# A change to a kernel

A Trainium2 kernel in raw Bass. Each change is traced through the code before it is run; then its result is given, and at the end why.

## The inputs

From the reference program:

~~~python
D_MODEL = 1024
BATCH = 1
SEQ = 128
DEPTH = 2
DEC_BATCH = 1
DEC_SEQ = 128
PAST_LEN = 128
GRID_W = 64
ROPE_BASE = 10000.0
HEAD_DIM = 64
A_HEADS = 6
A_KV_HEADS = 2
A_GROUP = A_HEADS // A_KV_HEADS
WINDOW = 128
WBLK = 128
B_HEADS = 4
NA_KH = 8
NA_KW = 16
C_HEADS = 6
C_Q_RANK = 256
C_KV_RANK = 128
C_NOPE = 64
C_ROPE = 32
C_V = 64
MIX_W = (A_HEADS + B_HEADS + C_HEADS) * HEAD_DIM
IN_WIDTHS = (A_HEADS * HEAD_DIM, A_KV_HEADS * HEAD_DIM, A_KV_HEADS * HEAD_DIM,
             B_HEADS * HEAD_DIM, B_HEADS * HEAD_DIM, B_HEADS * HEAD_DIM,
             C_Q_RANK, C_KV_RANK, C_ROPE)
IN_COLS = sum(IN_WIDTHS)
HEAD_SCALE = HEAD_DIM ** -0.5
C_SCALE = (C_NOPE + C_ROPE) ** -0.5
QBLK = 128
N_EXPERTS = 64
TOP_K = 6
MOE_GROUPS = 8
MOE_TOPK_GROUPS = 4
D_EXPERT = 256
D_SHARED = 256
ROUTED_SCALE = 2.5
MOE_BLK = 128
NEG = -1e30
EPS = 1e-6
kernel_name = "hybrid_dit_prefix_step"
~~~

The reference program's inputs, by name, type and shape:

~~~text
x_prompt: float32 [1, 128, 1024]
x_sample: float32 [1, 128, 1024]
cache_a_k: float32 [1, 2, 128, 2, 64]
cache_a_v: float32 [1, 2, 128, 2, 64]
cache_b_k: float32 [1, 2, 128, 4, 64]
cache_b_v: float32 [1, 2, 128, 4, 64]
cache_c_kv: float32 [1, 2, 128, 128]
cache_c_krope: float32 [1, 2, 128, 32]
c: float32 [1, 1024]
c_ctx: float32 [1024]
norm1_g: float32 [2, 1024]
norm2_g: float32 [2, 1024]
w_ada: float32 [2, 1024, 6144]
b_ada: float32 [2, 6144]
w_in: float32 [2, 1024, 1824]
a_sink: float32 [2, 6]
b_rpb: float32 [2, 4, 15, 31]
c_q_norm_g: float32 [2, 256]
c_w_uq: float32 [2, 256, 576]
c_kv_norm_g: float32 [2, 128]
c_w_ukv: float32 [2, 128, 768]
w_out: float32 [2, 1024, 1024]
router_w: float32 [2, 1024, 64]
router_bias: float32 [2, 64]
exp_w_gate: float32 [2, 64, 1024, 256]
exp_w_up: float32 [2, 64, 1024, 256]
exp_w_down: float32 [2, 64, 256, 1024]
sh_w_gate: float32 [2, 1024, 256]
sh_w_up: float32 [2, 1024, 256]
sh_w_down: float32 [2, 256, 1024]
final_norm_g: float32 [1024]
~~~

## The kernel

This version passes the check below. Parts that the changes do not touch are left out, as marked.

~~~python
from contextlib import ExitStack
import numpy as np
import concourse.bass as bass
from concourse import mybir
F32 = mybir.dt.float32
BF16 = mybir.dt.bfloat16
I32 = mybir.dt.int32
ALU = mybir.AluOpType
ACT = mybir.ActivationFunctionType
AX = mybir.AxisListType
P = 128
DEPTH, D, T = 2, 1024, 128
KD = D // P
NG = 2
HD, NH = 64, 16
A_H, A_KV, B_H, C_H = 6, 2, 4, 6
A_GROUP = A_H // A_KV
CQ, CKV, CR, CN = 256, 128, 32, 64
CD = CN + CR
WIDTHS = (A_H * HD, A_KV * HD, A_KV * HD, B_H * HD, B_H * HD, B_H * HD, CQ, CKV, CR)
OFF = [sum(WIDTHS[:i]) for i in range(len(WIDTHS) + 1)]
O_QA, O_KA, O_VA, O_QB, O_KB, O_VB, O_CQ, O_CKV, O_KR, IN_COLS = OFF
NZ = IN_COLS // 4
HEAD_SCALE = HD ** -0.5
C_SCALE = CD ** -0.5
GRID_W, NA_KH, NA_KW = 64, 8, 16
ROWS = T // GRID_W
EPS = 1e-6
NEG = -1e30
E, TOP_K, GROUPS, TOP_G, DE = 64, 6, 8, 4, 256
PER = E // GROUPS
ROUTED_SCALE = 2.5
XU = 32
# ... lines 34 to 46 stand in the diff
XP_MAX = XU // 2 + 1
SLOT = 6144
NSLOT = 4
CHUNK = 2048
# ... lines 51 to 57 stand in the diff
    loads = [(part, i, e) for i, (kind, u) in enumerate(ORDER) if u < STATIC for part in PARTS for e in range(FEW[kind])]
    for i, (kind, u) in enumerate(ORDER):
        if i == LOOP:
            loads += [(part, -1, e) for part in PARTS for e in range(2)]
        if u >= STATIC:
            loads += [(part, i, e) for part in PARTS for e in range(FEW[kind])]
    return loads
LOADS = chunk_loads()
AHEAD = sum(1 for part, i, e in LOADS if i >= 0 and ORDER[i][1] < STATIC)
def spent(n):
    part, i, e = LOADS[n]
    return (LOOP - 0.5 if i < 0 else i, PARTS.index(part))
def chunk_places():
    opened = [SPARE_C, SPARE_C + 1] + list(range(6)) + [ATTN_C, ATTN_W_C, MIXED_C] + list(range(6, RCH)) + [HT_C, WIDE_C]
    next_layer = list(range(RCH - SLOT // CHUNK, RCH)) + list(range(RCH - SLOT // CHUNK)) + list(range(RCH, NCH))
    place, before, holds = [], [], {}
    for n in range(len(LOADS)):
# ... lines 75 to 81 stand in the diff
            p = min(range(NCH), key=lambda c: spent(holds[c]))
        place.append(p)
        before.append(holds.get(p))
        holds[p] = n
    return place, before, holds
PLACE_OF, BEFORE, LAST = chunk_places()
LIGHT = min(u for kind, u in ORDER if kind == "Q")
PLACE = list(range(LIGHT)) + list(range(LIGHT + 2, E)) + [LIGHT, LIGHT + 1]
ROUTE = NG * (E + 2 * NU)
KEYT = 3
KH = A_KV + B_H + C_H
PAIRS = A_GROUP + B_H // 2
QSLOTS, KSLOTS = PAIRS + C_H, 1 + B_H // 2 + C_H
TURN = (0, 1, 2, 6, 3, 4, 5, 7, 8, 11, 13, 15, 9, 10, 12, 14)
BW = GRID_W + 2 * (NA_KW - 1)
BB = 6144
RPB_R, RPB_C = 2 * NA_KH - 1, 2 * NA_KW - 1
V_C, V_B, V_N1, V_N2, V_QG, V_ROWS = 0, 16, 64, 72, 80, 82
C_ROT64, C_ROT32, C_MASK, C_ID, C_UP = 0, 64, 96, 224, 352
C_CUM, C_TIE, C_SLOT, C_PART, C_EVEN, C_KEY, C_CAP, C_OVER, C_PLACE, C_COLS = 480, 608, 672, 800, 801, 817, 818, 882, 886, 950
def constants():
    t = np.arange(T)
    row, col = (t // GRID_W).astype(np.float32), (t % GRID_W).astype(np.float32)
    k = np.zeros((P, C_COLS), np.float32)
# ... lines 106 to 123 left out
    k[:E, C_KEY] = np.arange(E)[::-1] + np.where(np.arange(E) < STATIC, 32768, 0)
    cap = np.full(E, SLOTS["Q"])
    cap[AGAIN:] = SLOTS["D"]
    for kind, u in ORDER:
# ... lines 128 to 132 left out
def backbone(nc, I, consts, skew, rows, O):
    y_prompt, y_sample, new_ak, new_av, new_bk, new_bv, new_ckv, new_kr = O
    ctx = ExitStack()
    with ctx:
# ... lines 137 to 156 left out
        wide = sb("wide", [P, NG, D])
# ... lines 158 to 160 left out
        h2 = attn[:, 0:NG * D].rearrange("p (t d) -> p t d", t=NG)
# ... lines 162 to 211 left out
        posu = route_view([NG, NU])
        wu = route_view([NG, NU])
# ... lines 214 to 220 left out
        count_buf, list_buf = attn[:, NG * D + CHUNK:], attn_w[:, CHUNK:]
# ... lines 222 to 243 left out
        ohr = list_view([E], E)
        cap_e = list_view([2], E)
# ... lines 246 to 256 left out
        ysb = moe_view([D])
        sht = moe_view([2, NG * T])
        shift_rows = kt_buf[:, KEYT * KH * T - NG * D:]
        x1g = kt_buf[:, 0:KD * NG * T].rearrange("p (c n) -> p c n", c=KD)
        last_gains = heads[:, 0:D]
        root = rdiag
        row16, row2 = rdiag[0:16, 0, :], rdiag[0:2, 1, :]
        by_expert = ada_sb[0:E, 0:4 * T]
        beyond = rdiag[:].rearrange("p g n -> p (g n)")[0:E, 0:2 * T]
        ps = ctx.enter_context(nc.psum_tensor("ps", [P, 8, 512], F32))
        ident = tbl[:, C_ID:C_ID + P]
# ... lines 268 to 309 left out
        names = ("open_t", "xt_c", "ctanh", "csilu", "half_mm", "half_d", "first_sq", "ada_mm", "ada_c", "ada_t", "ada_add", "win_mm", "mod", "sq", "ssq", "ms", "zl_mm", "rs", "rdiag", "rs_mm",
                 "hn", "ht_d", "ht_a", "z_mm", "z_d", "z_a", "stat_d", "stat_a", "stat_r", "lat_d", "kcq_t",
                 "kcq_c", "qkv_mm", "qc_c", "v_mm", "v_c", "kn_mm", "kn_c", "rope", "qk_t", "qk_d", "qk_a", "s_mm", "nmax", "prob", "norm", "p_t", "pt_c",
                 "pv", "ot_d", "y_mm", "x1", "x1g", "root", "h2_s", "h2", "acc", "row_t", "row_c", "shr_mm", "shr", "logit", "lg", "rtanh",
                 "mask", "pos_mm", "cnt_mm", "key", "key_mm", "ohr", "exp_t", "exp_c", "xid_mm", "unit_mm", "nb", "cum_mm", "inr",
                 "one_t", "oneh", "ext_mm", "plan", "more", "units", "sh_mm",
                 "sh_th", "sh_a", "sh_t", "sht_c", "sel", "sw", "ga", "gb", "xga", "xgb", "gl", "gu", "th", "a",
                 "tt", "sa", "y0", "y1", "ya", "yb", "added", "x2",
                 "htn", "x2_t", "x2_sq", "x2g", "fin_a", "cval")
        S = {n: sem("s_" + n) for n in names}
# ... lines 320 to 325 left out
        def chunk(c):
            if c < RCH:
                return ring_buf[:, c * CHUNK:(c + 1) * CHUNK]
            return (attn[:, NG * D:NG * D + CHUNK], attn_w[:, 0:CHUNK], spare[:, 0:CHUNK], spare[:, CHUNK:2 * CHUNK],
# ... lines 330 to 399 left out
        def copy_set(eng, n, on_act):
# ... lines 401 to 403 left out
            if kind == "kr":
                dst = kt[CN:CD, :, 1 + B_H // 2:, :]
                src = ps[CN:CD, bank, 0:KEYT * T].rearrange("p (i n) -> p i n", i=KEYT).unsqueeze(2)\
                    .to_broadcast([CR, KEYT, C_H, T])
            elif kind == "k":
                dst = kt[:, i, 0:1 + B_H // 2, :]
                src = ps[:, bank, 0:3 * T].rearrange("p (s n) -> p s n", s=3)
            else:
# ... lines 412 to 415 left out
                src = ps[0:d, bank, 0:m * NG * T].rearrange("p (s t n) -> p s t n", s=m, t=NG)
            if on_act:
                eng.activation(dst, src, ACT.Copy, scale=scale).then_inc(S["qk_a"], 1)
            else:
                eng.tensor_scalar(dst, src, scale, None, ALU.mult).then_inc(S["qk_d"], 1)
        @block.sync
        def _(sp):
            sp.dma_start(wide[:, 0, :], I["x_prompt"][0]).then_inc(s_x, 16)
            sp.dma_start(wide[:, 1, :], I["x_sample"][0]).then_inc(s_x, 16)
            for ent in opening:
# ... lines 426 to 429 left out
                if ent[0] == "split":
                    _, h, part = ent
                    k0, k1 = SPLIT_K[part]
                    for s in range(2):
                        o = s * D + h * 512
                        sp.dma_start(split_of(h, part)[:, :, s, :], I["w_ada"][0, k0 * P:k1 * P, o:o + 512]
                                     .rearrange("(k p) n -> p k n", p=P)).then_inc(s_open[ent], 16)
                elif ent[0] == "row":
                    sp.dma_start(rows_of(0, 0)[:, 0, :], I["w_in"][0][0:P, :]).then_inc(s_open[ent], 16)
                elif ent == ("in", 0):
# ... lines 440 to 451 left out
            def attention_loads(l):
                for dst, src in ((cache_ckv, I["cache_c_kv"][0, l]),
# ... lines 454 to 460 left out
                    sp.dma_start(dst, src).then_inc(s_small, 16)
# ... lines 462 to 468 left out
            for l in range(DEPTH):
                w_in, w_out = I["w_in"][l], I["w_out"][l]
                es = entries[l]
                for i, ent in enumerate(es):
# ... lines 473 to 484 left out
                    if i >= NSLOT:
# ... lines 486 to 488 left out
                        elif before[0] == "in":
                            sp.wait_ge(S["win_mm"], NWIN * l + before[1] + 1)
                        elif before == ("opening", 2):
                            sp.wait_ge(S["half_mm"], 3)
                        elif before == ("opening", 3):
# ... lines 494 to 503 left out
                    elif ent[0] == "in":
# ... lines 505 to 507 left out
                    elif ent[0] == "out":
                        k0 = 4 * ent[1]
                        sp.dma_start(dst[:, 0:4 * D].rearrange("p (k n) -> p k n", k=4),
# ... lines 511 to 536 left out
                for n in range(AHEAD):
# ... lines 538 to 553 left out
                    load(part, ORDER[i][1] + e, chunk_of(l, n), s_chunk[chunk_of(l, n)])
# ... lines 555 to 560 left out
                for i, (kind, u) in enumerate(ORDER):
# ... lines 562 to 576 left out
                    if u < STATIC:
# ... lines 578 to 614 left out
        def _(pool):
            def bias_table(l):
                for h in range(B_H):
                    for r in range(3):
# ... lines 619 to 621 left out
                        src = I["b_rpb"][l, h, rr:rr + 1, :].to_broadcast([GRID_W, RPB_C])
                        pool.dma_start(out, src).then_inc(s_skew, 16)
# ... lines 624 to 640 left out
            for l in range(DEPTH):
# ... lines 642 to 650 left out
                for r in range(ROWS):
                    for c in range(ROWS):
                        rr = c - r + ROWS - 1
                        src = bass.AP(skew.tensor, skew.offset + rr * BB + NA_KW - 1,
                                      [[BW, GRID_W], [3 * BB, B_H], [1, GRID_W]])
                        pool.dma_start(bias_b[r * GRID_W:(r + 1) * GRID_W, :, c * GRID_W:(c + 1) * GRID_W],
                                       src).then_inc(s_bias, 16)
# ... lines 658 to 671 left out
                pool.dma_start(shift_rows, rows[0:1, :].to_broadcast([P, NG * D])).then_inc(s_shift, 16)
# ... lines 673 to 675 left out
            pool.dma_start(last_gains, I["final_norm_g"].rearrange("(o n) -> o n", o=1).to_broadcast([P, D]))\
# ... lines 677 to 680 left out
        def _(pe):
# ... lines 682 to 689 left out
            pe.transpose(ps[:, 6, 0:V_B], vec_rows[0:V_B, 0, :], ident[0:V_B, 0:V_B]).then_inc(S["open_t"], 1)
            pe.wait_ge(s_x, 32)
            for h in range(2):
                for c in range(4 * h, 4 * h + 4):
                    for t in range(NG):
                        last = pe.transpose(xview[:, c, t * T:(t + 1) * T], wide[:, t, c * P:(c + 1) * P], ident)
# ... lines 696 to 698 left out
            for l in range(DEPTH):
                last = pe.transpose(ps[:, 4, l * P:l * P + V_ROWS], vec_rows[:, l, :], ident[0:V_ROWS, 0:V_ROWS])
# ... lines 701 to 733 left out
            def ada_turn(n):
                pe.wait_ge(S["ada_c"], n + (2 if n >= ada_first[1] else 1))
                for j in range(4):
                    last = pe.transpose(ps[:, 7, j * P:(j + 1) * P], ada_sb[:, j * P:(j + 1) * P], ident)
# ... lines 738 to 747 left out
            def split_turn(h):
                pe.wait_ge(S["half_d"], 2 * h + 1)
                for j in (2 * h, 2 * h + 1):
                    last = pe.transpose(ps[:, 6, j * P:(j + 1) * P], ada_sb[:, j * P:(j + 1) * P], ident)
# ... lines 752 to 777 left out
            pe.wait_ge(S["hn"], 1)
# ... lines 779 to 796 left out
            for l in range(DEPTH):
# ... lines 798 to 804 left out
                for i in range(NWIN):
# ... lines 806 to 811 left out
                    for k in range(*WIN_K[i]):
# ... lines 813 to 818 left out
                        for t, n in order:
                            if l and (k, t, n) == (0, 1, 3):
                                pe.wait_ge(S["ada_c"], ada_first[l] + 1)
                            if (k, t, n) == (0, 1, 0):
                                pe.wait_ge(S["hn"], 2 * l + 1)
                            last = in_product(l, i, k, t, n)
                            if k == KD - 1:
                                if (t, n) == (1, 3):
                                    last.then_inc(S["zl_mm"], 1)
                                elif n == 2:
# ... lines 829 to 834 left out
                for t in range(NG):
                    for c in range(2):
                        last = pe.transpose(ps[:, 0, (2 * c + t) * T:(2 * c + t + 1) * T],
                                            z[:, t, O_CQ + c * P:O_CQ + (c + 1) * P], ident)
                last.then_inc(S["kcq_t"], 1)
                pe.wait_ge(s_small, 16 * 8 * (l + 1))
                for i in range(KEYT):
                    src = cache_ckv if i == 2 else z[:, i, O_CKV:O_KR]
                    last = pe.transpose(ps[:, 1, i * T:(i + 1) * T], src, ident)
# ... lines 844 to 869 left out
                def head_set(n):
# ... lines 871 to 874 left out
                    elif n == 3:
                        pe.wait_ge(S["qc_c"], 2 * l + 2)
                    elif n < 6:
                        pe.wait_ge(S["v_c"], 3 * l + n - 3)
                    elif n % 2 == 0:
# ... lines 880 to 882 left out
                    if kind == "kr":
                        for i in range(KEYT):
                            src = cache[:, 768 + CKV - CN:928] if i == 2 else z[:, i, O_KR - CN:IN_COLS]
                            last = pe.transpose(ps[0:CD, bank, i * T:(i + 1) * T], src, ident)
                    elif kind == "k":
                        for s in range(1 + B_H // 2):
                            last = pe.transpose(ps[:, bank, s * T:(s + 1) * T], key_pair(s, i), ident)
                    elif kind == "q":
                        for a in range(i, min(i + 2, PAIRS)):
                            for t in range(NG):
                                o = ((a - i) * NG + t) * T
                                last = pe.transpose(ps[:, bank, o:o + T], pair_of(a, t), ident)
                    else:
                        for h in range(i, i + 2):
                            for t in range(NG):
                                o = ((h - i) * NG + t) * T
                                last = pe.transpose(ps[0:CD, bank, o:o + T], qc[:, t, h, :], ident)
# ... lines 900 to 925 left out
                def probs_by_key(n):
                    pe.wait_ge(S["norm"], NSG * l + n + 1)
                    for j in range(4):
                        last = pe.transpose(ps[:, P_BANK[n % 2], j * T:(j + 1) * T], pr[:, n % 2, j * T:(j + 1) * T], ident)
# ... lines 930 to 946 left out
                def shift_row():
                    pe.transpose(ps[0:16, 6, 0:P], modl[:, l, 24:24 + KD, :].rearrange("p c g -> p (c g)"), ident)
# ... lines 949 to 952 left out
                def out_product(c, k0, k1):
                    for k in range(k0, k1):
                        w = ring[:, slots[l][("out", k // 4)], (k % 4) * D + c * P:(k % 4) * D + (c + 1) * P]
# ... lines 956 to 1016 left out
                for t in range(NG):
                    for c in range(KD):
                        pe.matmul(ps[:, 2 + 2 * t + c // 4, (c % 4) * P:(c % 4 + 1) * P], x1g[:, c, t * T:(t + 1) * T],
                                  ident, start=(c % 4 == 0), stop=False, is_transpose=True, skip_group_check=True)
                pe.wait_ge(s_shift, 32 * (l + 1))
                for t in range(NG):
                    pe.wait_ge(S["root"], 2 * l + t + 1)
                    for h in range(2):
                        last = pe.matmul(ps[:, 2 + 2 * t + h, :], root[:, t, :],
                                         shift_rows.rearrange("p (c g n) -> p g c n", c=KD, g=NG)[:, t, 4 * h:4 * h + 4, :],
                                         start=False, stop=True, skip_group_check=True)
                    last.then_inc(S["h2_s"], 1)
                pe.wait_ge(S["mask"], l + 1)
                pe.matmul(ps[:, 6, 0:E], tbl[:, C_UP:C_UP + P], mask[:, 0, :], start=True, stop=True)
                pe.matmul(ps[:, 6, E:2 * E], tbl[:, C_UP:C_UP + P], mask[:, 1, :], start=True, stop=False)
                pe.matmul(ps[:, 6, E:2 * E], ones[:], mask[:, 0, :], start=False, stop=True)\
                    .then_inc(S["pos_mm"], 1)
                for i in range(NG):
                    last = pe.matmul(ps[0:E, 7, 0:2], mask[:, i, :], ones[:, 0:2], start=(i == 0), stop=(i == 1))
                last.then_inc(S["cnt_mm"], 1)
                def order_experts():
                    pe.wait_ge(S["key"], l + 1)
                    pe.matmul(ps[0:E, 7, 64:128], ones[0:E, 0:E], kdiag[:], start=True, stop=True)\
                        .then_inc(S["key_mm"], 1)
                def list_experts():
                    pe.wait_ge(S["ohr"], l + 1)
                    pe.matmul(ps[0:1, 7, 128:128 + E], tbl[0:E, C_PART:C_PART + 1], ohr[:], start=True, stop=True)\
                        .then_inc(S["xid_mm"], 1)
# ... lines 1045 to 1056 stand in the diff
                    pe.wait_ge(s_shared, 48 * l + 48)
                    pe.wait_ge(S["htn"], l + 1)
                    for k in range(KD):
                        last = pe.matmul(ps[:, 7, :], ht[:, k, t * T:(t + 1) * T], sh_gate_up[:, :, k, :],
                                         start=(k == 0), stop=(k == KD - 1))
                    last.then_inc(S["sh_mm"], 1)
                def shared_by_feature():
                    for c in range(2):
                        last = pe.transpose(ps[:, 7, c * T:(c + 1) * T], act_[:, 1, c * P:(c + 1) * P], ident)
                    last.then_inc(S["sh_t"], 1)
                def shared_down():
                    pe.wait_ge(S["sht_c"], 2 * l + 2)
                    for c in range(KD):
                        for k in range(2):
                            last = pe.matmul(xview[:, c, :], sh_down[:, k, c * P:(c + 1) * P], sht[:, k, :],
                                             start=False, stop=(k == 1), skip_group_check=True)
                def count_units():
                    pe.wait_ge(S["nb"], l + 1)
                    pe.matmul(ps[0:XU, 7, 128:128 + 2 * E], nbb[:, 0:XU], tbl[0:E, C_CUM:C_CUM + 2 * E],
                              start=True, stop=True).then_inc(S["cum_mm"], 1)
                def units_by_expert():
                    pe.wait_ge(S["inr"], l + 1)
                    pe.transpose(ps[0:E, 7, 0:XU], inr[:], ident[0:XU, 0:XU]).then_inc(S["one_t"], 1)
                    pe.matmul(ps[:, 7, 64:64 + 2 * XU], ones[0:XU, :], diag[:], start=True, stop=True)\
                        .then_inc(S["one_t"], 1)
                def slots_beyond():
                    pe.wait_ge(S["oneh"], l + 1)
                    for i in range(4):
                        src = beyond[:, i * T:(i + 1) * T] if i < 2 else by_expert[:, i * T:(i + 1) * T]
                        last = pe.matmul(ps[:, 7, 256 + i * XU:256 + (i + 1) * XU], src, oneh[:], start=True, stop=True)
# ... lines 1087 to 1098 left out
                def step(J, kind, i, extra=None, end=False):
# ... lines 1100 to 1106 left out
                            pe.wait_ge(s_xload[part], (extra + 1) * 32)
                    def add(b, of, signal=False):
                        pe.wait_ge(S["ya" if b == 0 else "yb"], of)
                        for c in range(4 * b, 4 * b + 4):
                            last = pe.matmul(xview[:, c, :], ysb[:, c * P:(c + 1) * P], sa[:, 0:NG * T],
                                             start=(i == 1 and c % 2 == 0), stop=True, skip_group_check=True)
                            if signal and c % 2 == 1:
                                last.then_inc(S["added"], 1)
                    def add_step_before():
                        add(0, J)
                        add(1, J)
                    pe.wait_ge(S["xga"], J + 1)
                    if i:
                        pe.wait_ge(S["xgb"], J + 1)
                    for part, signal, b in (("gate", "gl", 6), ("up", "gu", 7)):
                        if end and b == 7:
                            add_step_before()
                            for _ in range(WARM_LAST):
                                pe.matmul(ps[:, 7, :], ident, tbl[:, 0:512], start=True, stop=True)
                        wait_for(part)
                        for t in range(NG):
                            if b == 7 and i == SHARED[t]:
                                pe.wait_ge(S["sh_a"], 2 * l + t + 1)
                            if b == 7 and i == SHARED[t] + 1:
# ... lines 1131 to 1136 stand in the diff
                            pe.wait_ge(S["oneh"], l + 1)
                        if b == 7 and i == PLAN + 3:
                            pe.wait_ge(S["more"], l + 1)
                        for k in range(KD):
                            if k == 4 and b == 6 and i == 0:
                                pe.wait_ge(S["xgb"], J + 1)
                            for e in range(FEW[kind]):
                                last = pe.matmul(ps[w * e:w * (e + 1), b, 0:DE], xg[:, k, w * e:w * (e + 1)],
                                                 half_of(chunk_of(l, load_of(part, i, e)))[:, k, :],
                                                 start=(k == 0), stop=(k == KD - 1))
                        last.then_inc(S[signal], 1)
                    if i and not end:
                        add_step_before()
                    if i == SHARED[2]:
                        shared_down()
                    if not end:
                        g = gather(J + 1)
                        next(g)
                        next(g)
                    pe.wait_ge(S["sw"], J + 1)
                    pe.wait_ge(S["a"], J + 1)
                    for t in range(NG):
                        pe.transpose(ps[:, 7, t * T:(t + 1) * T], pickw[:, t, :], ident)
# ... lines 1160 to 1165 stand in the diff
                    if end:
                        pe.wait_ge(s_last, 16 * FEW[kind] * (l + 1))
                    else:
                        wait_for("down")
                    for b in range(2):
                        if not end:
                            pe.wait_ge(S["xga" if b == 0 else "xgb"], J + 2)
                        if end and b == 1:
                            wait_for("down")
                        for k in range(2):
                            for e in range(FEW[kind]):
                                last = pe.matmul(ps[w * e:w * (e + 1), 4 + b, :],
                                                 sa[:, 256 + k * P + w * e:256 + k * P + w * (e + 1)],
# ... lines 1179 to 1207 stand in the diff
                    step(done + i, ORDER[i][0], i)
                again = pe.value_load(xpairs[0:1, 0:1], min_val=1, max_val=XP_MAX)
                with pe.Fori(0, again) as x:
                    step(x + (done + LOOP), "D", -1, x + xdone)
                done, xdone = again + done, again + xdone
                for i in range(LOOP, STEPS):
                    step(done + i, ORDER[i][0], i, end=(i == STEPS - 1))
                done = done + STEPS
            for i in range(4):
                pe.wait_ge(S["x2"], 4 * (DEPTH - 1) + i + 1)
                for t in range(NG):
                    for c in (2 * i, 2 * i + 1):
                        last = pe.transpose(ps[:, 4 + 2 * t + c // 4, (c % 4) * P:(c % 4 + 1) * P],
                                            xt[:, c, t * T:(t + 1) * T], ident)
                last.then_inc(S["x2_t"], 1)
        @block.scalar
        def _(act):
            own = [0]
            def then(ins):
                own[0] += 1
                ins.then_inc(s_act, 1)
                act.wait_ge(s_act, own[0])
            def squares(stream, at):
                for i in range(4):
                    act.wait_ge(stream, at + i + 1)
                    act.activation(wide[:].rearrange("p a b -> p (a b)")[:, i * 512:(i + 1) * 512],
                                   xt[:].rearrange("p a b -> p (a b)")[:, i * 512:(i + 1) * 512],
                                   ACT.Square).then_inc(S["sq"], 1)
            act.dma_start(ident, consts[:, C_ID:C_ID + P]).then_inc(s_const, 16)
# ... lines 1237 to 1244 left out
            for t in range(NG):
                act.activation(ht[:].rearrange("p a b -> p (a b)")[:, t * D:(t + 1) * D], wide[:, t, :], ACT.Square,
                               accum_out=st[:, t:t + 1]).then_inc(S["first_sq"], 1)
            act.wait_ge(S["open_t"], X_TURNED + 1)
            act.activation(xt[:, 4:8, :], xview[:, 4:8, :], ACT.Copy).then_inc(S["xt_c"], 1)
# ... lines 1250 to 1253 left out
            for l in range(DEPTH):
# ... lines 1255 to 1257 left out
                act.wait_ge(S["hn"], 2 * l + 1)
# ... lines 1259 to 1271 left out
                for t in range(NG):
                    act.wait_ge(S["z_mm"] if t == 0 else S["win_mm"], l + 1 if t == 0 else NWIN * (l + 1))
                    act.activation(z[:, t, NZ:2 * NZ], ps[:, 4 * t + 1, 0:NZ], ACT.Copy).then_inc(S["z_a"], 1)
                act.wait_ge(S["lat_d"], l + 1)
                for t in range(NG):
                    act.activation(z[:, t, 3 * NZ:O_CQ], ps[:, 4 * t + 3, 0:O_CQ - 3 * NZ], ACT.Copy)
                    act.activation(z[:, t, O_KR:IN_COLS], ps[:, 4 * t + 3, O_KR - 3 * NZ:NZ], ACT.Copy)\
                        .then_inc(S["z_a"], 1)
                act.wait_ge(S["kcq_t"], 2 * l + 2)
                act.activation(ckvt[:].rearrange("p a b -> p (a b)"), ps[:, 1, 0:KEYT * T], ACT.Copy)\
                    .then_inc(S["kcq_c"], 1)
                for c in range(C_H):
                    act.wait_ge(S["kn_mm"], C_H // 2 * l + c // 2 + 1)
                    o = CN * (c % 2)
                    act.activation(kt[0:CN, :, 1 + B_H // 2 + c, :],
                                   ps[o:o + CN, 2 + c // 2, 0:KEYT * T].rearrange("p (i n) -> p i n", i=KEYT), ACT.Copy)\
# ... lines 1288 to 1304 left out
                def key_copy(n):
# ... lines 1306 to 1308 left out
                    act.activation(pt[:, n % 2, :], ps[:, P_BANK[n % 2], :], ACT.Copy).then_inc(S["pt_c"], 1)
                probs(0)
                for n in range(NSG):
                    if n + 1 < NSG:
                        probs(n + 1)
                    if n == 0:
                        act.wait_ge(S["row_t"], l + 1)
                        act.activation(row16, ps[0:16, 6, 0:P], ACT.Copy)
                        for g in range(NG):
                            last = act.activation(row2[:, g * E:(g + 1) * E], ps[0:NG, 6, P:P + E], ACT.Copy,
                                                  scale=ident[0:NG, g:g + 1])
# ... lines 1320 to 1329 left out
                for t in range(NG):
                    act.activation(root[:, t, :], ident, ACT.Copy, scale=root_c[:, t:t + 1]).then_inc(S["root"], 1)
                act.wait_ge(s_out, 96 * (l + 1))
                for t in range(NG):
                    act.wait_ge(S["h2_s"], 2 * l + t + 1)
                    act.activation(h2[:, t, :].rearrange("p (b c a) -> p c a b", b=KD, c=KD),
                                   ps[:, 2 + 2 * t:4 + 2 * t, :].rearrange("p h (c a b) -> p (h c) a b", c=KD // 2, b=KD),
                                   ACT.Copy, scale=rs[:, t:t + 1]).then_inc(S["h2"], 1)
                def copy_second(G):
                    act.wait_ge(S["gb"], G + 1)
                    act.activation(xg[:, 4:8, :].rearrange("p a b -> p (a b)"), ps[:, 5, :], ACT.Copy)\
                        .then_inc(S["xgb"], 1)
                def step(J, shared=None, end=False):
                    act.wait_ge(S["gl"], J + 1)
                    if shared is not None:
                        act.wait_ge(S["sh_a"], 2 * l + shared + 1)
                    act.activation(th[:], ps[:, 6, 0:DE], ACT.Tanh, scale=0.5).then_inc(S["th"], 1)
                    act.wait_ge(S["tt"], J + 1)
                    act.activation(sa[:], ps[:, 7, :], ACT.Copy).then_inc(S["sa"], 1)
                    if not end:
                        copy_second(J + 1)
                    if shared is not None:
                        act.wait_ge(S["sh_t"], 2 * l + shared + 1)
                        act.activation(sht[:, :, shared * T:(shared + 1) * T],
                                       ps[:, 7, 0:2 * T].rearrange("p (c n) -> p c n", c=2), ACT.Copy)\
# ... lines 1355 to 1362 stand in the diff
                    act.activation(th[:], ps[:, 7, 0:DE], ACT.Tanh, scale=0.5).then_inc(S["sh_th"], 1)
                with act.Fori(0, SHARED[0]) as r:
                    step(r + done)
                for i in range(SHARED[0], LOOP):
                    if i in SHARED[0:2]:
                        shared_tanh(SHARED.index(i))
                        step(done + i, shared=SHARED.index(i))
                    else:
                        step(done + i)
                act.wait_ge(S["more"], l + 1)
                again = act.value_load(xpairs[0:1, 0:1], min_val=1, max_val=XP_MAX)
                with act.Fori(0, again) as x:
                    step(x + (done + LOOP))
                done = again + done
                with act.Fori(LOOP, STEPS - 1) as r:
                    step(r + done)
                step(done + (STEPS - 1), end=True)
                done = done + STEPS
            for h in range(2):
                act.wait_ge(S["x2_t"], 2 * h + 2)
                for t in range(NG):
                    act.activation(ht[:, 4 * h + 2 * t:4 * h + 2 * t + 2, :].rearrange("p a b -> p (a b)"),
                                   ps[:, 4 + 2 * t + h, :], ACT.Square, accum_out=parts[:, t, h:h + 1])                        .then_inc(S["x2_sq"], 1)
            act.wait_ge(S["rs"], 2 * DEPTH + 1)
            for h in range(2):
                act.wait_ge(S["x2g"], 2 * h + 2)
                act.activation(wide[:, 1, h * 512:(h + 1) * 512], wide[:, 1, h * 512:(h + 1) * 512], ACT.Copy,
                               scale=rs[:, 1:2]).then_inc(S["fin_a"], 1)
        @block.vector
        def _(dve):
# ... lines 1393 to 1397 left out
            def mean_square(n, b):
                dve.wait_ge(S["ssq"], n - 1)
                dve.tensor_scalar(ms[:], ps[:, b, 0:4].rearrange("p (g c) -> p g c", g=NG)[:, :, 0], 1.0 / D, EPS,
                                  ALU.mult, ALU.add).then_inc(S["ms"], 1)
            def diagonals(n):
                dve.wait_ge(S["rs"], n)
                for g in range(NG):
                    last = dve.tensor_scalar(rdiag[:, g, :], ident, rs[:, g:g + 1], None, ALU.mult)
# ... lines 1406 to 1423 left out
            dve.tensor_scalar(ms[:], st[:, 0:NG], 1.0 / D, EPS, ALU.mult, ALU.add).then_inc(S["ms"], 1)
# ... lines 1425 to 1432 left out
            normed(4, KD, 5).then_inc(S["hn"], 1)
# ... lines 1434 to 1450 left out
            dve.wait_ge(S["hn"], 1)
# ... lines 1452 to 1475 left out
            for l in range(DEPTH):
                mod, cols = modl[:, l], colsl[:, l]
                if l:
# ... lines 1479 to 1485 left out
                    normed(4, KD, 5).then_inc(S["hn"], 1)
                    dve.wait_ge(S["ada_mm"], 3 * ada_first[l] + 1)
                    dve.tensor_copy(ada_sb[:], ps[:, 7, :]).then_inc(S["ada_c"], 1)
                    dve.wait_ge(S["hn"], 2 * l + 1)
# ... lines 1490 to 1527 left out
                def rotate(x, at, width, heads, signal=None):
# ... lines 1529 to 1535 left out
                    dve.tensor_tensor(x[:, :, 0, :], tmp[0], tmp[1], ALU.subtract)
# ... lines 1537 to 1688 left out
                then(dve.tensor_copy(posu[:, :, 0:STATIC], pos1[:, :, 0:STATIC]))
                def choose(kind, u):
                    few, w = FEW[kind], SLOTS[kind]
                    at = posu[:, :, bass.ds(u, few)] if not isinstance(u, int) else posu[:, :, u:u + few]
# ... lines 1693 to 1697 left out
                def weigh(kind, u, G):
                    few, w = FEW[kind], SLOTS[kind]
                    at = wu[:, :, bass.ds(u, few)] if not isinstance(u, int) else wu[:, :, u:u + few]
                    dve.wait_ge(S["sel"], G + 1)
                    dve.tensor_tensor(pickw[:].rearrange("p t (e s) -> p t e s", e=few),
                                      pick[:].rearrange("p t (e s) -> p t e s", e=few),
                                      at.unsqueeze(3).to_broadcast([P, NG, few, w]), ALU.mult).then_inc(S["sw"], 1)
                choose(*ORDER[0])
                then(dve.reciprocal(wsum[:], wsum[:]))
                for t in range(NG):
                    last = dve.tensor_scalar(we[:, t, :], repl[:, t, :], wsum[:, t:t + 1], 0.5 * ROUTED_SCALE,
                                             ALU.mult, ALU.mult)
                then(last)
                dve.wait_ge(S["cnt_mm"], l + 1)
                dve.tensor_copy(key[:, 2:3], ps[0:E, 7, 0:1])
                then(dve.tensor_scalar(key[:, 0:1], ps[0:E, 7, 0:1], float(E), tbl[0:E, C_KEY:C_KEY + 1],
                                       ALU.mult, ALU.add))
                dve.tensor_scalar(kdiag[:], ident[0:E, 0:E], key[:, 0:1], None, ALU.mult).then_inc(S["key"], 1)
                dve.tensor_copy(wu[:, :, 0:STATIC], we[:, :, 0:STATIC])
                dve.wait_ge(S["key_mm"], l + 1)
                then(dve.tensor_scalar(cmpk[:], ps[0:E, 7, 64:128], key[:, 0:1], None, ALU.is_gt))
                then(dve.tensor_reduce(place[:, 0:1], cmpk[:], AX.X, ALU.add))
                then(dve.tensor_scalar(place[:, 1:2], place[:, 0:1], 1.0, None, ALU.add))
                dve.tensor_scalar(ohr[:], tbl[0:E, C_PLACE:C_PLACE + E], place[:, 1:2], None, ALU.is_equal)\
                    .then_inc(S["ohr"], 1)
                def copy_first(G):
                    dve.wait_ge(S["ga"], G + 1)
                    dve.tensor_copy(xg[:, 0:4, :].rearrange("p a b -> p (a b)"), ps[:, 4, :]).then_inc(S["xga"], 1)
                copy_first(done)
# ... lines 1727 to 1736 stand in the diff
                then(dve.tensor_tensor(cap_e[:, 1:2], key[:, 2:3], cap_e[:, 0:1], ALU.subtract))
# ... lines 1738 to 1746 stand in the diff
                    number = tbl[0:XU, C_PART:C_PART + 1]
                    dve.tensor_scalar(fin[:], cum[:, 0:E], number, None, ALU.is_le)
                    dve.tensor_scalar(inr[:], cum[:, E:2 * E], number, None, ALU.is_le)
                    then(dve.tensor_scalar(ns[:], cum[:, E:2 * E], -1.0, number, ALU.mult, ALU.add))
                    then(dve.tensor_tensor(inr[:], inr[:], fin[:], ALU.subtract))
                    then(dve.tensor_tensor(ns[:], ns[:], inr[:], ALU.mult))
                    dve.tensor_reduce(uv[:, 0:1], ns[:], AX.X, ALU.add)
                    then(dve.tensor_reduce(uv[:, 1:2], fin[:], AX.X, ALU.add))
                    dve.tensor_scalar(uv[:, 2:3], uv[:, 0:1], float(SLOTS["D"]), None, ALU.mult)
                    then(dve.tensor_scalar(uv[:, 3:4], uv[:, 1:2], float(E - 1), None, ALU.min))
                    dve.tensor_scalar(diag[:, 0:XU], ident[0:XU, 0:XU], uv[:, 2:3], None, ALU.mult)
                    dve.tensor_scalar(diag[:, XU:2 * XU], ident[0:XU, 0:XU], uv[:, 3:4], None, ALU.mult)\
                        .then_inc(S["inr"], 1)
                def units_by_expert():
                    then(dve.tensor_scalar(fin[0:1, 0:16], tbl[0:1, C_EVEN:C_EVEN + 16], cum[0:1, E - 1:E], None,
                                           ALU.is_lt))
                    then(dve.tensor_reduce(xcount[:, 0:1], fin[0:1, 0:16], AX.X, ALU.add))
                    dve.tensor_scalar(xpairs, xcount[:, 0:1], 1.0, None, ALU.add)
                    dve.wait_ge(S["one_t"], 2 * l + 2)
                    dve.tensor_copy(urow[:], ps[:, 7, 64:64 + 2 * XU])
                    dve.tensor_copy(oneh[:], ps[0:E, 7, 0:XU]).then_inc(S["oneh"], 1)
                def slots_beyond():
                    dve.wait_ge(S["ext_mm"], l + 1)
                    dve.wait_ge(S["oneh"], l + 1)
                    for t in range(NG):
                        dve.tensor_tensor(posu[:, t, E:E + XU], ps[:, 7, 256 + t * XU:256 + (t + 1) * XU],
                                          urow[:, 0:XU], ALU.subtract)
                        dve.tensor_copy(wu[:, t, E:E + XU], ps[:, 7, 256 + (2 + t) * XU:256 + (3 + t) * XU])
                    dve.memset(posu[:, :, E + XU:NU], 0.0)
                    dve.memset(wu[:, :, E + XU:NU], 0.0)
                    dve.tensor_copy(xexp[:, E:E + XU], urow[0:1, XU:2 * XU]).then_inc(S["more"], 1)
                def step(J, i, kind=None, u=None):
                    if kind is not None:
                        dve.wait_ge(S["gb"], J + 1)
                        dve.wait_ge(S["sw"], J + 1)
                        choose(kind, u)
                    dve.wait_ge(S["th"], J + 1)
                    dve.scalar_tensor_tensor(a1[:], th[:], 1.0, ps[:, 6, 0:DE], ALU.add, ALU.mult).then_inc(S["cval"], 1)
                    dve.wait_ge(S["cval"], J + 1)
                    dve.wait_ge(S["gu"], J + 1)
                    dve.tensor_tensor(act_[:, 0, :], a1[:], ps[:, 7, 0:DE], ALU.mult).then_inc(S["a"], 1)
                    if kind is not None:
                        copy_first(J + 1)
# ... lines 1790 to 1797 stand in the diff
                        units_by_expert()
# ... lines 1799 to 1805 stand in the diff
                        dve.wait_ge(S["hn"], 2 * l + 2)
                        shape(range(KD), gs2, 24, mod).then_inc(S["htn"], 1)
                for i, (kind, u) in enumerate(ORDER[1:LOOP] + (("D", AGAIN),)):
                    if i in SHARED[0:2]:
                        shared_act(SHARED.index(i))
                    step(done + i, i, kind, u)
                again = dve.value_load(xpairs[0:1, 0:1], min_val=1, max_val=XP_MAX)
                after = bass.ds(2 * again + AGAIN, FEW["D"])
                first = slice(ORDER[LOOP][1], ORDER[LOOP][1] + FEW["D"])
                dve.tensor_copy(posu[:, :, after], posu[:, :, first])
                then(dve.tensor_copy(wu[:, :, after], wu[:, :, first]))
                with dve.Fori(0, again) as x:
                    step(x + (done + LOOP), -1, "D", 2 * x + (AGAIN + 2))
                done = again + done
                for i in range(LOOP, STEPS - 1):
                    step(done + i, i, *ORDER[i + 1])
                step(done + (STEPS - 1), STEPS - 1)
                done = done + STEPS
                for c in range(KD):
                    if c % 2 == 0:
                        dve.wait_ge(S["added"], 4 * l + c // 2 + 1)
                    for g in range(NG):
                        last = dve.scalar_tensor_tensor(xt[:, c, g * T:(g + 1) * T], xview[:, c, g * T:(g + 1) * T],
                                                        mod[:, 40 + c, g:g + 1], xt[:, c, g * T:(g + 1) * T],
# ... lines 1830 to 1843 left out
            dve.tensor_scalar(ms[:], ms[:], 1.0 / D, EPS, ALU.mult, ALU.add).then_inc(S["ms"], 1)
# ... lines 1845 to 1854 left out
_OUTS = [(1, T, D), (1, T, D), (1, DEPTH, T, A_KV, HD), (1, DEPTH, T, A_KV, HD), (1, DEPTH, T, B_H, HD),
         (1, DEPTH, T, B_H, HD), (1, DEPTH, T, CKV), (1, DEPTH, T, CR)]
def kernel(**inputs):
# ... lines 1858 to 1867 left out
    skew = nc.dram_tensor("skew", (B_H, 3, BB), F32, kind="Internal").ap()
    outs = [nc.dram_tensor(f"out_{i}", s, F32, kind="ExternalOutput").ap() for i, s in enumerate(_OUTS)]
    rows = nc.dram_tensor("rows", (1, NG * D), F32, kind="Internal").ap()
# ... lines 1871 to 1873 left out
~~~

## The check

Each version is built for the chip and then run in the instruction-level simulator with its race detector on. The run must end, and the outputs must be finite and agree with the reference within bounds. A version can fail by a data race, a semaphore race, a deadlock, NaN or inf, wrong values, a read of memory that it has not written, or a refusal by the build. The simulator fills memory that was never written with NaN and refuses most reads of bytes that still belong to an earlier tile.

## Change 1, to the kernel above

~~~diff
--- before.py
+++ after.py
@@ -34,13 +34,14 @@
 NU = E + XU + 2
 FEW = {"S": 1, "D": 2, "Q": 4}
 SLOTS = {"S": 128, "D": 64, "Q": 32}
-ORDER = (("D", 0), ("Q", 18), ("D", 2), ("Q", 22), ("D", 4), ("Q", 26), ("D", 8), ("Q", 30), ("Q", 34), ("Q", 38), ("D", 10),
-         ("Q", 42), ("D", 12), ("S", 6), ("Q", 46), ("Q", 50), ("S", 7), ("D", 14), ("Q", 54), ("D", 16), ("Q", 58))
+ORDER = (("D", 0), ("D", 2), ("Q", 18), ("D", 4), ("Q", 22), ("Q", 26), ("D", 8), ("Q", 30), ("S", 6), ("Q", 34),
+         ("D", 10), ("Q", 38), ("Q", 42), ("D", 12), ("S", 7), ("Q", 46), ("D", 14), ("Q", 50), ("Q", 54), ("D", 16), ("Q", 58))
 STEPS = len(ORDER)
 LOOP = 10
-SHARED = (6, 8, 9)
+SHARED = (7, 8, 9)
+NORM = 5
 PLAN = 2
-WARM_LAST = 5
+WARM_LAST = 3
 DOWN_LOAD = 5
 STATIC = 6
 AGAIN = sum(FEW[kind] for kind, u in ORDER)
@@ -51,7 +52,8 @@
 RCH = NSLOT * SLOT // CHUNK
 NCH = RCH + 5
 ONCE = 2
-LONG_SPENT = 9
+LONG_SPENT = 13
+LAST_ROUNDS = 4
 ATTN_C, ATTN_W_C, SPARE_C, MIXED_C, HT_C, WIDE_C = RCH, RCH + 1, RCH + 2, RCH + 4, NCH, NCH + 1
 PARTS = ("gate", "up", "down")
 def chunk_loads():
@@ -75,7 +77,7 @@
         turn = (len(LOADS) - 1 - n) // NCH
         if n < NCH + ONCE:
             p = opened[n]
-        elif turn < 2:
+        elif turn < LAST_ROUNDS:
             unused = [c for c in range(NCH) if holds[c] < len(LOADS) - (turn + 1) * NCH]
             p = min((c for c in unused if holds[c] <= n - LONG_SPENT), key=next_layer.index)
         else:
@@ -1045,12 +1047,12 @@
                 def slots_by_expert():
                     for i in range(4):
                         src = (pos1 if i < 2 else we)[:, i % 2, :]
-                        last = pe.transpose(ps[0:E, 0, i * T:(i + 1) * T], src, ident)
+                        last = pe.transpose(ps[0:E, 6, i * T:(i + 1) * T], src, ident)
                     last.then_inc(S["exp_t"], 1)
                 def slots_by_unit():
                     pe.wait_ge(S["exp_c"], l + 1)
                     for i in range(4):
-                        last = pe.matmul(ps[:, 1, i * E:(i + 1) * E], by_expert[:, i * T:(i + 1) * T], ohr[:],
+                        last = pe.matmul(ps[:, 7, i * E:(i + 1) * E], by_expert[:, i * T:(i + 1) * T], ohr[:],
                                          start=True, stop=True)
                     last.then_inc(S["unit_mm"], 1)
                 def shared_gate_up(t):
@@ -1131,6 +1133,8 @@
                                 pe.wait_ge(S["sht_c"], 2 * l + t + 1)
                         if b == 7 and i == 0:
                             pe.wait_ge(S["plan"], l + 1)
+                        if b == 7 and i == 1:
+                            pe.wait_ge(S["units"], l + 1)
                         if b == 7 and i == PLAN + 1:
                             pe.wait_ge(S["inr"], l + 1)
                         if b == 7 and i == PLAN + 2:
@@ -1160,6 +1164,8 @@
                     for c in range(2):
                         last = pe.transpose(ps[:, 7, 256 + c * P:256 + (c + 1) * P], act_[:, 0, c:DE:2], ident)
                     last.then_inc(S["tt"], 1)
+                    if i == 0:
+                        slots_by_expert()
                     if not end:
                         next(g)
                     pe.wait_ge(S["sa"], J + 1)
@@ -1179,29 +1185,27 @@
                                                  down_of(chunk_of(l, load_of("down", i, e)))[:, k, b * 512:(b + 1) * 512],
                                                  start=(k == 0), stop=(k == 1))
                         last.then_inc(S["y0" if b == 0 else "y1"], 1)
+                        if b == 0 and i == 0:
+                            slots_by_unit()
                         if b == 0 and i == PLAN:
                             count_units()
                         if b == 0 and i == PLAN + 1:
                             units_by_expert()
                         if b == 0 and i == PLAN + 2:
                             slots_beyond()
-                        if b == 0 and i == SHARED[0] - 1:
+                        if b == 0 and i == NORM:
                             spread(2 * l + 2, 7)
                         if b == 0 and i in SHARED[0:2]:
                             shared_by_feature()
                         if end:
                             add(b, J + 1, signal=True)
-                    if i == 0:
-                        pe.wait_ge(S["units"], l + 1)
                 pe.wait_ge(S["h2"], 2 * l + 2)
                 g = gather(done)
                 next(g)
                 next(g)
                 order_experts()
-                slots_by_expert()
                 next(g)
                 list_experts()
-                slots_by_unit()
                 for i in range(LOOP):
                     if i in SHARED[0:2]:
                         shared_gate_up(SHARED.index(i))
@@ -1355,8 +1359,6 @@
                             .then_inc(S["sht_c"], 1)
                     act.wait_ge(S["y1"], J + 1)
                     act.activation(ysb[:, 512:1024], ps[:, 5, :], ACT.Copy).then_inc(S["yb"], 1)
-                act.wait_ge(S["exp_t"], l + 1)
-                act.activation(by_expert[:], ps[0:E, 0, :], ACT.Copy).then_inc(S["exp_c"], 1)
                 copy_second(done)
                 def shared_tanh(t):
                     act.wait_ge(S["sh_mm"], 2 * l + t + 1)
@@ -1727,10 +1729,6 @@
                 dve.wait_ge(S["xid_mm"], l + 1)
                 dve.tensor_copy(xexp[:, 0:E], ps[0:1, 7, 128:128 + E]).then_inc(S["plan"], 1)
                 weigh(*ORDER[0], done)
-                dve.wait_ge(S["unit_mm"], l + 1)
-                units = ps[:, 1, 0:4 * E].rearrange("p (i u) -> p i u", i=4)
-                dve.tensor_copy(posu[:, :, STATIC:E], units[:, 0:NG, STATIC:E])
-                dve.tensor_copy(wu[:, :, STATIC:E], units[:, NG:2 * NG, STATIC:E]).then_inc(S["units"], 1)
                 dve.wait_ge(S["ohr"], l + 1)
                 then(dve.tensor_tensor(cmpk[:], ohr[:], tbl[0:E, C_CAP:C_CAP + E], ALU.mult))
                 then(dve.tensor_reduce(cap_e[:, 0:1], cmpk[:], AX.X, ALU.add))
@@ -1738,9 +1736,17 @@
                 then(dve.tensor_scalar(cnt[:], tbl[0:E, C_OVER:C_OVER + 4], cap_e[:, 1:2], None, ALU.is_lt))
                 then(dve.tensor_reduce(key[:, 1:2], cnt[:], AX.X, ALU.add))
                 dve.tensor_scalar(nbb[:], ones[0:E, :], key[:, 1:2], None, ALU.mult).then_inc(S["nb"], 1)
-                dve.wait_ge(S["exp_c"], l + 1)
-                dve.tensor_scalar(beyond[:], by_expert[:, 0:2 * T], cap_e[:, 0:1], None, ALU.subtract)
-                dve.wait_ge(S["units"], l + 1)
+                def slots_by_expert():
+                    dve.wait_ge(S["exp_t"], l + 1)
+                    dve.tensor_copy(by_expert[:], ps[0:E, 6, :]).then_inc(S["exp_c"], 1)
+                def slots_by_unit():
+                    dve.wait_ge(S["unit_mm"], l + 1)
+                    units = ps[:, 7, 0:4 * E].rearrange("p (i u) -> p i u", i=4)
+                    dve.tensor_copy(posu[:, :, STATIC:E], units[:, 0:NG, STATIC:E])
+                    dve.tensor_copy(wu[:, :, STATIC:E], units[:, NG:2 * NG, STATIC:E]).then_inc(S["units"], 1)
+                    dve.wait_ge(S["exp_c"], l + 1)
+                    dve.tensor_scalar(beyond[:], by_expert[:, 0:2 * T], cap_e[:, 0:1], None, ALU.subtract)
+                    dve.wait_ge(S["units"], l + 1)
                 def count_units():
                     dve.wait_ge(S["cum_mm"], l + 1)
                     then(dve.tensor_copy(cum[:], ps[0:XU, 7, 128:128 + 2 * E]))
@@ -1790,8 +1796,12 @@
                     dve.wait_ge(S["tt"], J + 1)
                     if kind is not None:
                         weigh(kind, u, J + 1)
+                    if i == 0:
+                        slots_by_expert()
                     dve.wait_ge(S["y0"], J + 1)
                     dve.tensor_copy(ysb[:, 0:512], ps[:, 4, :]).then_inc(S["ya"], 1)
+                    if i == 0:
+                        slots_by_unit()
                     if i == PLAN:
                         count_units()
                     if i == PLAN + 1:
@@ -1799,7 +1809,7 @@
                     if i == PLAN + 2:
                         slots_beyond()
                         diagonals(2 * l + 2)
-                    if i == SHARED[0] - 1:
+                    if i == NORM:
                         dve.wait_ge(S["rs_mm"], 2 * l + 2)
                         normed(0, 4, 7)
                         normed(4, KD, 7).then_inc(S["hn"], 1)
~~~

### Trace

1. The hunks in order.
 - Constants: `ORDER` is permuted, `SHARED` goes from (6, 8, 9) to (7, 8, 9), `NORM = 5` is new, `WARM_LAST` goes from 5 to 3.
 - Chunk plan: `LONG_SPENT` goes from 9 to 13, and `LAST_ROUNDS = 4` replaces 2.
 - PE helpers: `slots_by_expert` moves from bank 0 to bank 6, `slots_by_unit` from bank 1 to bank 7.
 - PE step: a `units` wait before the up product of i = 1; both helpers are now called inside step 0; `spread` is keyed to `NORM`; the trailing `units` wait and the two early calls go.
 - ACT: the `by_expert` copy that incremented `exp_c` goes.
 - DVE: the copy to `by_expert`, the `units` copies and `beyond` move into step 0; the norm block is keyed to `NORM`.

2. Is `ORDER` still the same set? It holds eight D (0, 2, 4, 8, 10, 12, 14, 16), S 6 and 7, and eleven Q (18 to 58). `AGAIN` = 16 + 2 + 44 = 62, and E = 64 leaves the pair 62, 63 for the loop. `STATIC` = 6 covers D 0, 2, 4. The set matches, and `LIGHT` stays 18.

3. Can the chunk plan's `min` meet an empty sequence, which would stop the build? RCH = 12, NCH = 17, and `opened` has 2+6+3+6+2 = 19 entries, equal to NCH + ONCE. `LOADS` has 3·62 + 6 = 192 entries. `turn < 4` begins at n = 124. The 17 chunks then hold loads 107 to 123; a tie in `spent`, which picks the lowest chunk, only changes which chunk holds which. The filter `holds[c] <= n - LONG_SPENT` admits about 5 + k chunks at the k-th pick, of which k are used. At n = 141 the holds are exactly 124 to 140, the limit is 128, and five are eligible; the same holds for the later rounds. Some chunk always remains.

4. Can a load wait on a step that needs that load? In the last rounds the previous holder is at least 13 loads back. One part of a step takes at most four loads, so the holder's group ends by about n-10, before n. No cycle appears there. The wait lines in the sync block are left out.

5. Are positions and weights written before DVE reads them? At i = 0, `choose` and `weigh` take `ORDER[1]` = ("D", 2), within `0:STATIC`, which `posu[:, :, 0:STATIC]` and `wu[:, :, 0:STATIC]` have filled. At i = 1 the next unit is ("Q", 18), and step 0's `slots_by_unit` ends on `dve.wait_ge(S["units"], l + 1)` after both copies. Closed by that wait.

6. Is bank 6 free when PE transposes into it in step 0? The gate product's readers are ACT's tanh and DVE's `a1`. PE has passed `pe.wait_ge(S["a"], J + 1)`, and `a` follows both, since DVE waits `th` and `cval`. The next writer is the gate of step 1; before it PE's `slots_by_unit` waits `exp_c`, incremented by DVE's copy out of bank 6. Both ends are closed.

7. Is bank 7 free for `slots_by_unit` in step 0? ACT's `sa` copy was its last reader, and `pe.wait_ge(S["sa"], J + 1)` precedes the down product. The next writer is the up product of step 1, now behind `pe.wait_ge(S["units"], l + 1)`. The result is 4·64 = 256 columns, inside the bank. DVE reads PSUM and writes SBUF, which is legal. Closed.

8. Does the moved handshake deadlock? PE emits `tt`, then the transposes with `exp_t`, then the third `next(g)`, the `sa` wait, and the first down half with `y0`. DVE waits `tt`, weighs, waits `exp_t`, increments `exp_c`, then waits `y0`, copies, and waits `unit_mm`. PE reaches `unit_mm` after `exp_c`. No circle among the printed lines. `beyond` is written after `exp_c`; its reader waits on `oneh`, a later DVE increment. Fine.

9. `NORM` = 5 equals the old `SHARED[0] - 1`, so `spread` into bank 7 and `htn` stay at step 5. `shared_gate_up(0)` now comes at i = 7, after `htn`. Fine.

10. `SHARED` now places the two shared halves in neighbouring steps 7 and 8. Who orders bank 7 between them? In step 7, after the first down half, PE runs `shared_by_feature()`, which transposes into `ps[:, 7, c * T:(c + 1) * T]`, columns 0 to 255, and increments `sh_t`. ACT in step 7 does `act.wait_ge(S["sh_t"], 2 * l + shared + 1)`, then reads `ps[:, 7, 0:2 * T]` into `sht`, incrementing `sht_c`.
 The PE loop for i = 8 begins `if i in SHARED[0:2]: shared_gate_up(SHARED.index(i))`, before `step`. Its first write is `pe.matmul(ps[:, 7, :], ...)`, all 512 columns.

11. Which waits lie on PE between the transposes of step 7 and that write? The second down half waits on `xgb` at J + 2. ACT makes that increment in `copy_second(J + 1)`, which precedes the `sht` copy in its queue, so it says nothing of the copy. Then `shared_gate_up(1)` waits on `s_shared` at 48·l + 48 and on `htn` at l + 1; both were already met for t = 0. Neither is raised by ACT after the copy.

12. Does the `sht_c` wait help? It stands in step at `if b == 7 and i == SHARED[t] + 1:` with `2 * l + t + 1`. For t = 0 that is i = 8, in the up product, which PE issues after `shared_gate_up(1)`. Under (6, 8, 9) it fell in step 7, before the second shared product of step 8. ACT's `yb`, incremented after the copy, is next waited on for J + 1 in step 8's `add_step_before`, also too late. `shared_gate_up` and the loop around it are fully printed, so no left-out line stands between.

13. Could queue order cover it? PE and ACT are separate streams, and the Trainium skill's architecture overview says engines synchronize only through semaphores. ACT has only the `sht` copy left to do after `sh_t`, while PE has the second down half; that is timing, not an order. The PSUM page of the Trainium skill adds that a TensorE write and a ScalarE read on one bank and quadrant at once collide. The same bytes are also read and overwritten with no ordering, in both layers.

14. The remaining reuse is sound: `shared_down` waits `sht_c` at 2l + 2, and step 9's up product waits for t = 1. No shared product precedes step 9.

15. Weighing: the build plan, the moved handshake and the static reads all close. The open fault is the unordered pair on bank 7, ACT's `sht` copy of step 7 against PE's shared gate-up of step 8. It holds on every schedule, since no semaphore joins the two. The race detector is expected to report it in layer 0, ahead of any wrong value.

Verdict before the run: it fails with a data race (chance of passing: 5 in 100).

### Result

The version failed with a data race.

~~~text
PsumBankConflict: PSUM bank conflict (core 0): PE WRITE(ps) and the earlier DVE READ(ps) both use PSUM bank 7, partitions 0-31, and nothing orders them: the earlier instruction is DVE instruction #307 and engine PE is only synchronized with DVE instructions through #303.
Prior Instruction I-10184 : DVE TensorTensor out=[dt.float32@ht_set+1024:[[2048, 128], [1, 1024]]] in=[dt.float32@xt_set+1024:[[2048, 128], [1, 1024]], dt.float32@ps_set+3840:[[4096, 128], [0, 4], [1, 256]]] op=AluOpType.mult  update:S[s_hn]++1
Current Instruction I-4227 :  PE Matmult wait:S[s_chunk12]>=64 out=[dt.float32@ps_set+3584:[[4096, 64], [1, 256]]] in=[dt.float32@ring_set+18432:[[24576, 128], [1, 256]], dt.float32@kt_buf_set+512:[[4608, 128], [1, 64]]] start_tensor_calc=True stop_tensor_calc=False tile_size=(128, 64) tile_position=(0, 0) 
~~~

## Trying a fix

The earlier instruction is a DVE read at `ps` offset 3840 = 7·512 + 256, raising `s_hn`: `normed(4, KD, 7)` of step 5. The current one is a PE write at 3584 with 64 output partitions: the up product of step 6, `("D", 8)`. PE is synchronized with DVE only through #303, before #307. With `SHARED[0]` at 6, `shared_gate_up(0)` and its `htn` wait preceded step 6. `SHARED = (7, 8, 9)` moved it behind that step while `NORM` stayed 5, so step 9 of the trace was wrong. PE needs an `hn` wait before that write. Placed at `NORM + 1`, it keeps both constants. The same slip, found in trace steps 10 to 13, needs an `sht_c` wait before the second shared product.

~~~diff
--- before.py
+++ after.py
@@ -1057,4 +1057,6 @@
                     last.then_inc(S["unit_mm"], 1)
                 def shared_gate_up(t):
+                    if t:
+                        pe.wait_ge(S["sht_c"], 2 * l + t)
                     pe.wait_ge(s_shared, 48 * l + 48)
                     pe.wait_ge(S["htn"], l + 1)
@@ -1134,4 +1136,6 @@
                         if b == 7 and i == 0:
                             pe.wait_ge(S["plan"], l + 1)
+                        if b == 7 and i == NORM + 1:
+                            pe.wait_ge(S["hn"], 2 * l + 2)
                         if b == 7 and i == 1:
                             pe.wait_ge(S["units"], l + 1)
~~~

`hn` reaches 2l+2 only after both step 5 reads, and DVE needs only step 5's `rs_mm`, which PE issues earlier. `sht_c` reaches 2l+1 after ACT's copy in step 7, whose `gb`, `sh_t` and earlier inputs PE has already issued. Neither wait closes a circle. The remaining risk is a fault behind these two in the chunk plan, whose wait lines are partly left out; a pass is likely. Chance of passing: 83 in 100.

The patched version passed the check.

The pass confirms that the two waits together leave no race that the check reports and no deadlock; the patched version was not run on a chip. They cure the fault. Given up is the overlap of step 6's up product with the norm reads; the `sht_c` hunk was not tested alone. In the forecast, "DVE needs only" `rs_mm` is false: step 5 also waits, among others, on `y0`, which PE likewise issues earlier.

## Why change 1 failed

The rule is that an engine may rewrite a PSUM bank, in quadrants that another engine reads, only once a wait orders it after that engine's last read. Step 6's `xga` wait covers DVE only through `copy_first`, which DVE issues before the norm, so the old protection came with the shared product alone. A run on a chip could come out wrong: the Trainium skill's PSUM page says a TensorE write and a VectorE read on one bank and quadrant at once collide, even at disjoint columns.

The trace in hindsight. The outcome was right by another pair than the one reported. Step 9 decided it: "`shared_gate_up(0)` now comes at i = 7, after `htn`. Fine." overlooks the up product of step 6. Step 15 is false in "The open fault is the unordered pair", since an earlier one was open, and its forecast of the detector's report is false too. Step 14's "The remaining reuse is sound" fails for the same reuse. Step 13's "only the `sht` copy left" omits the `y1` wait and the `ysb` copy. The fault of steps 10 to 12 follows from the printed lines, but no run reported it; the patched version orders that pair with its `sht_c` wait. Step 4 leaned on left-out sync lines.

To carry over. When a stage moves to another step, list every wait that it carried and check which other use of the same memory relied on it, starting with the step it left.
